# A change to a kernel

A Trainium2 kernel in raw Bass. Each change is traced through the code before it is run; then its result is given, and at the end why.

## The inputs

From the reference program:

~~~python
D_MODEL = 1024
BATCH = 1
SEQ = 1024
DEPTH = 1
DEC_BATCH = 8
DEC_SEQ = 4
PAST_LEN = 2048
PAGE_SIZE = 128
N_HEADS = 8
N_KV_HEADS = 2
HEAD_DIM = 64
Q_GROUP = N_HEADS // N_KV_HEADS
WINDOW = 128
ATTN_WIDTH = N_HEADS * HEAD_DIM
KV_WIDTH = N_KV_HEADS * HEAD_DIM
SGU_GROUPS = 4
SGU_WIDTH = D_MODEL // 2
SGU_GROUP_DIM = SGU_WIDTH // SGU_GROUPS
CHUNK = 128
N_GROUPS = 4
EXPERTS_PER_GROUP = 4
N_EXPERTS = N_GROUPS * EXPERTS_PER_GROUP
TOP_K = 2
D_EXPERT = 256
D_IN = ATTN_WIDTH + 2 * KV_WIDTH + 2 * SGU_WIDTH + 2 * D_MODEL
EPS = 1e-6
NEG_INF = -1e30
kernel_name = "hybrid_swa_sink_sgu_hmoe_step"
_drawn_inputs = setup_inputs
def setup_inputs(seed: int = 0) -> dict:
    key = jax.random.key(seed)
    ks = jax.random.split(key, 26)
    def nrm(k, shape, scale):
        return jax.random.normal(k, shape, jnp.float32) * scale
    cache_shape = (DEPTH, DEC_BATCH, WINDOW, N_KV_HEADS, HEAD_DIM)
    return {
        "x_prompt": nrm(ks[0], (BATCH, SEQ, D_MODEL), 1.0),
        "x_sample": nrm(ks[1], (DEC_BATCH, DEC_SEQ, D_MODEL), 1.0),
        "cache_k_win": nrm(ks[2], cache_shape, 1.0),
        "cache_v_win": nrm(ks[3], cache_shape, 1.0),
        "norm1_g": 1.0 + nrm(ks[4], (DEPTH, D_MODEL), 0.02),
        "w_in": nrm(ks[5], (DEPTH, D_MODEL, D_IN), D_MODEL ** -0.5),
        "q_norm_g": 1.0 + nrm(ks[6], (DEPTH, HEAD_DIM), 0.02),
        "k_norm_g": 1.0 + nrm(ks[7], (DEPTH, HEAD_DIM), 0.02),
        "attn_sinks": nrm(ks[8], (DEPTH, N_HEADS), 0.5),
        "ln_v_g": 1.0 + nrm(ks[9], (DEPTH, SGU_WIDTH), 0.02),
        "ln_v_b": nrm(ks[10], (DEPTH, SGU_WIDTH), 0.02),
        "w_spatial": nrm(ks[11], (DEPTH, SGU_GROUPS, CHUNK, CHUNK), 0.5 * CHUNK ** -0.5),
        "b_spatial": 1.0 + nrm(ks[12], (DEPTH, SGU_GROUPS, CHUNK), 0.1),
        "w_branch_a": nrm(ks[13], (DEPTH, ATTN_WIDTH, D_MODEL), ATTN_WIDTH ** -0.5),
        "w_branch_b": nrm(ks[14], (DEPTH, SGU_WIDTH, D_MODEL), SGU_WIDTH ** -0.5),
        "w_out": nrm(ks[15], (DEPTH, D_MODEL, D_MODEL), D_MODEL ** -0.5),
        "norm2_g": 1.0 + nrm(ks[16], (DEPTH, D_MODEL), 0.02),
        "w_router_group": nrm(ks[17], (DEPTH, D_MODEL, N_GROUPS), D_MODEL ** -0.5),
        "b_router_group": nrm(ks[18], (DEPTH, N_GROUPS), 0.01),
        "w_router_expert": nrm(ks[19], (DEPTH, D_MODEL, N_EXPERTS), D_MODEL ** -0.5),
        "b_router_expert": nrm(ks[20], (DEPTH, N_EXPERTS), 0.01),
        "w_exp_gate": nrm(ks[21], (DEPTH, N_EXPERTS, D_MODEL, D_EXPERT), D_MODEL ** -0.5),
        "w_exp_up": nrm(ks[22], (DEPTH, N_EXPERTS, D_MODEL, D_EXPERT), D_MODEL ** -0.5),
        "w_exp_down": nrm(ks[23], (DEPTH, N_EXPERTS, D_EXPERT, D_MODEL), D_EXPERT ** -0.5),
    }
def setup_inputs(seed=0):
    import zlib
    import numpy as np
    out = dict(_drawn_inputs(seed))
    spreads = {}
    factors = {'q_norm_g': 7.52,
     'k_norm_g': 2.701,
     'attn_sinks': 64.0,
     'ln_v_g': 24.016,
     'ln_v_b': 22.647,
     'b_router_group': 3.91,
     'b_router_expert': 12.592,
     'norm2_g': 3.42}
    for name, (base, spread) in spreads.items():
        noise = np.random.default_rng([zlib.crc32(name.encode()), seed]).standard_normal(out[name].shape)
        drawn = base * np.exp(spread * noise) if base else spread * noise
        out[name] = __import__('jax').numpy.asarray(drawn.astype(out[name].dtype))
    for name, factor in factors.items():
        out[name] = (out[name] * factor).astype(out[name].dtype)
    return out
~~~

## The kernel

This version passes the check below. Parts that the changes do not touch are left out, as marked.

~~~python
import itertools
import math
from contextlib import ExitStack
import concourse.bass as bass
from concourse import mybir
F32 = mybir.dt.float32
F32R = mybir.dt.float32r
I32 = mybir.dt.int32
ALU = mybir.AluOpType
ACT = mybir.ActivationFunctionType
AX_X = mybir.AxisListType.X
P = 128
D = 1024
KD = D // P
# ... lines 15 to 17 left out
NTOK = SEQ + NS
# ... lines 19 to 21 left out
AW = HEADS * HD
KVW = KV * HD
QKV = AW + 2 * KVW
WIN = 128
NP = QKV // P
SG = 4
SW = 512
KE = AW // P
# ... lines 30 to 33 left out
TC = NTOK // 3
HALF = NTOK // 2
# ... lines 36 to 57 left out
DMA = 16
# ... lines 59 to 62 left out
def product(eng, out, lhs, rhs, nk, first=True, last=True):
    for k in range(nk):
        lh, ll = lhs(k)
        rh, rl = rhs(k)
        eng.matmul(out, lh, rh, start=first and k == 0, stop=False)
        eng.matmul(out, lh, rl, start=False, stop=False)
        mm = eng.matmul(out, ll, rh, start=False, stop=last and k == nk - 1)
    return mm
def w_tile(io, c):
    return io["w_tiles"][c].rearrange("p (k c) -> p k c", k=KD)
def bank(psum, n):
    return psum[:, n, :]
def u_bank(psum, c):
    return bank(psum, 2 + c)
class Step:
    def __init__(self, eng, sem):
        self.eng, self.sem, self.n = eng, sem, 0
# ... lines 80 to 83 left out
class Flow:
    def __init__(self, sem, start=2):
        self.sem, self.start = sem, start
    def begin(self, eng):
        eng.sem_inc(self.sem, self.start)
# ... lines 89 to 92 left out
    def wait_alone(self, eng, n, passed):
        eng.wait_ge(self.sem, self.after(n))
        eng.sem_inc(passed, 1)
def attention_phase(nc, io, keep, psum):
    ident, hT, oaT = keep["ident"], (keep["hT_hi"], keep["hT_lo"]), (keep["oaT_hi"], keep["oaT_lo"])
    SK = WIN + NS
    with ExitStack() as ctx:
        def sb(name, shape, dt=F32):
            return ctx.enter_context(nc.sbuf_tensor(name, shape, dt))
        def brief(names_shapes):
            with ExitStack() as short:
                return [short.enter_context(nc.sbuf_tensor(name, shape, F32)) for name, shape in names_shapes]
        def sem(name):
            keep["used"].append(keep["early_semaphores"].enter_context(nc.semaphore("a_" + name)))
            return keep["used"][-1]
        w_hi, w_lo = keep["w_hi"], keep["w_lo"]
        sp_sb, kT, x_norm, h_raw, pT, qT = brief((("sp_sb", [P, 1 + KV, G, 2 * WIN]), ("kT", [P, NT, P]), ("x_norm", [P, D]),
                                                  ("h_raw", [P, 2, 4, P]), ("pT", [P, 2, G, P]), ("qT", [P, G, P])))
        _, pT_spread = brief((("ahead_of_pT", [P, SG * NTOK + 2 * KD * P]), ("pT_spread", [P, SPREAD])))
# ... lines 112 to 117 stand in the diff
        z, _ = brief((("z_qkv", [P, AW + KVW]), ("behind_z", [P, G * KV * HD])))
        qT_spread = sb("qT_spread", [P, SPREAD])
# ... lines 120 to 123 left out
        w_raw, x_in = brief((("qkv_w_raw", [P, 2, KD, P]), ("x_in", [P, 2, D])))
        ln_g, ln_b = sb("ln_g", [P, SG, P]), sb("ln_b", [P, SG, P])
        vs, act_v = sb("vs", [P, 2, SW]), sb("act_v", [P, 2, SW])
# ... lines 127 to 131 left out
        vs_raw = [w_raw[:, 0], x_in[:, 1, :].rearrange("p (k c) -> p k c", k=KD), x_in[:, 0, :].rearrange("p (k c) -> p k c", k=KD),
# ... lines 133 to 171 left out
        w_in = [sem(f"w_in_{c}") for c in range(NP)]
# ... lines 173 to 193 left out
        k_cache_in, v_cache_in = sem("k_cache_in"), sem("v_cache_in")
        vs_in, vs_hi_made, vs_lo_made = [sem(f"vs_in_{c}") for c in range(4)], sem("vs_hi_made"), sem("vs_lo_made")
# ... lines 196 to 202 stand in the diff
        mixed, mix_added, mix_ready, vs_stored = sem("v_mixed"), sem("v_mix_added"), sem("v_mix_ready"), sem("v_vs_stored")
        spT_made, spT_copied, so_made, so_copied = sem("spT_made"), sem("spT_copied"), sem("so_made"), sem("so_copied")
# ... lines 205 to 210 stand in the diff
            return 2 * t + (1 if t < PT else 2)
        def q_count(t):
# ... lines 213 to 218 left out
        block = ctx.enter_context(nc.Block())
        @block.sync
        def _(sp):
# ... lines 222 to 227 left out
            def load_xT(t):
                if t == 2:
                    sp.wait_ge(first_turned, 1)
                if t >= 3:
                    sp.wait_ge(h_scaled, 2 * (t - 1))
                sp.dma_start(xT_tile[t % 2][:, :, 0:rows(t)], io["xT"][:, :, toks(t)]).then_inc(xT_came[t % 2], DMA)
            load_x(0)
            sp.dma_start(small[:, :], io["small"]).then_inc(small_in, DMA)
            for n, c in enumerate(W_ORDER):
# ... lines 237 to 247 stand in the diff
                if t >= 3:
                    store_h(t - 2)
            for cached, new in (("cache_k", "new_k_s"), ("cache_v", "new_v_s")):
                sp.dma_start(io[new][0, :, 0:WIN - DEC_T], io[cached][0, :, DEC_T:WIN]).then_inc(kv_stored, DMA)
            def load_vs(c):
                sp.dma_start(vs_raw[c], w_tile(io, OFF_VS // P + c)).then_inc(vs_in[c], DMA)
# ... lines 254 to 267 left out
            sp.wait_ge(k_out_made, 1)
            sp.dma_start(io["new_k_p"][0, 0].rearrange("s k d -> s (k d)"),
# ... lines 270 to 279 stand in the diff
            sp.wait_ge(zeroed, 1)
# ... lines 281 to 287 stand in the diff
                sp.dma_start(io["new_v_s"][0, b, WIN - DEC_T:WIN].rearrange("s k d -> s (k d)"),
                             v_ring[b * DEC_T:(b + 1) * DEC_T, PT % 4, :]).then_inc(kv_stored, DMA)
            sp.wait_ge(k_out_made, 2)
            for b in range(DEC_B):
                sp.dma_start(io["new_k_s"][0, b, WIN - DEC_T:WIN].rearrange("s k d -> s (k d)"),
# ... lines 293 to 298 stand in the diff
            sp.wait_ge(kv_stored, DMA * (3 + 2 * DEC_B))
            sp.wait_ge(vs_made, NT)
# ... lines 301 to 304 left out
        def _(pool):
# ... lines 306 to 320 left out
            def h_low(t):
                for half in range(2):
                    pool.wait_ge(h_hi_made, 2 * t + half + 1)
                    ks = slice(4 * half, 4 * half + 4)
                    pool.tensor_tensor(hT[1][:, ks, toks(t)], h_raw[:, half, :, 0:rows(t)],
                                       hT[0][:, ks, toks(t)].bitcast(F32), ALU.subtract).then_inc(h_lo_made, 1)
# ... lines 327 to 394 left out
        def _(act):
# ... lines 396 to 450 left out
            def probs(t, gp):
                u = 2 * t + gp
                k0 = block_keys(t)
# ... lines 454 to 476 left out
            for n, c in enumerate(W_ORDER):
                act.wait_ge(w_in[c], DMA)
                act.activation(w_hi[:, :, c * P:(c + 1) * P], raw[c], ACT.Copy).then_inc(w_hi_made, 1)
# ... lines 480 to 484 left out
            def vs_high(c):
                act.wait_ge(vs_in[c], DMA)
                act.wait_ge(q_made, NT)
                act.activation(w_hi[:, :, c * P:(c + 1) * P], vs_raw[c], ACT.Copy).then_inc(vs_hi_made, 1)
# ... lines 489 to 523 left out
            def gelu(t):
                n = rows(t)
                act.wait_ge(v_made, t + 1)
# ... lines 527 to 533 stand in the diff
                act.activation(s_scores[kv], s_scores[kv], ACT.Exp, bias=ntop[:, kv, 0:1], accum_out=den[:, kv, 0:1])
                ins = act.activation(sink_e[:, kv, 0:1], s_sinks[:, kv:kv + 1], ACT.Exp, bias=ntop[:, kv, 0:1])
# ... lines 536 to 538 left out
            act.wait_ge(so_made, 1)
            act.wait_ge(first_in, DMA)
            act.activation(first_u[1][:, :, :], first_u[0][:, :, :], ACT.Copy).then_inc(first_hi_made, 1)
# ... lines 542 to 546 left out
        def _(pe):
# ... lines 548 to 576 left out
            def project_kv(t):
# ... lines 578 to 582 left out
                product(pe, bank(psum, 1)[0:n, 0:QKV - AW], lambda k: (hT[0][:, k, toks(t)], hT[1][:, k, toks(t)]),
                        lambda k: (w_hi[:, k, AW:], w_lo[:, k, AW:]), KD).then_inc(kv_made, 1)
# ... lines 585 to 618 left out
            def scores(t, gp):
                u = 2 * t + gp
                k0 = block_keys(t)
# ... lines 622 to 641 left out
            def values(t, gp):
# ... lines 643 to 647 left out
                first = block_keys(t) // WIN
# ... lines 649 to 684 left out
            def sample_values():
# ... lines 686 to 688 left out
                for kv in range(KV):
                    d = slice(kv * HD, (kv + 1) * HD)
# ... lines 691 to 693 left out
                mm.then_inc(so_made, 1)
            def sample_o_turn():
                pe.wait_ge(so_copied, 1)
                flat = o_sb[:, :, :, :].rearrange("p g k d -> p (g k d)")
                for c in range(KE):
                    mm = pe.transpose(bank(psum, 4)[:, c * P:c * P + NS], flat[0:NS, c * P:(c + 1) * P], ident[0:NS, 0:NS])
                mm.then_inc(oT_made, 1)
# ... lines 701 to 708 stand in the diff
                    pe.wait_ge(kT_copied, NT)
                else:
                    pe.wait_ge(v_gelu, t - 1)
                mm = product(pe, bank(psum, t % 2)[0:n, :], lambda k: (hT[0][:, h + k, toks(t)], hT[1][:, h + k, toks(t)]),
                             lambda k: (w_hi[:, h + k, 0:SW], w_lo[:, h + k, 0:SW]), KD // 2, first=half == 0, last=half == 1)
# ... lines 714 to 778 left out
            sample_o_turn()
            for t in range(3, NT):
# ... lines 781 to 793 stand in the diff
            def mean_square(t):
                n = rows(t)
# ... lines 796 to 798 left out
            def first_h_scale():
                dve.wait_ge(first_turned, 1)
                for half in range(2):
                    ks = slice(4 * half, 4 * half + 4)
                    dve.tensor_tensor(h_raw[:, half, :, :], bank(psum, 6 + half).rearrange("p (k c) -> p k c", k=4),
                                      g1[:, ks].unsqueeze(2).broadcast_to([P, 4, P]), ALU.mult).then_inc(h_scaled, 1)
# ... lines 805 to 848 left out
            def mask_scores(t, gp):
                u = 2 * t + gp
                k0 = block_keys(t)
# ... lines 852 to 864 left out
            def copy_pT(t, gp):
# ... lines 866 to 869 left out
                first = block_keys(t) // WIN
                dve.tensor_copy(pT[:, first:, :, :].rearrange("p a g c -> p (a g c)"),
                                psum[:, 6 + first:8, :].rearrange("p a c -> p (a c)")).then_inc(pT_copied, 1)
# ... lines 873 to 885 left out
            def oa_low(t):
                dve.wait_ge(oa_hi_made, t + 1)
                src = o_n if t < PT else bank(psum, 4)
                dve.tensor_tensor(oaT[1][:, :, toks(t)],
                                  src.rearrange("p (k c) -> p k c", k=KE)[:, :, 0:rows(t)],
                                  oaT[0][:, :, toks(t)].bitcast(F32), ALU.subtract).then_inc(oa_lo_made, 1)
# ... lines 892 to 895 left out
            for half in range(2):
                ks = slice(4 * half, 4 * half + 4)
                for n, c in enumerate(W_ORDER[0:KV_TILES]):
                    dve.wait_ge(w_hi_made, n + 1)
                    dve.tensor_tensor(w_lo[:, ks, c * P:(c + 1) * P], raw[c][:, ks],
                                      w_hi[:, ks, c * P:(c + 1) * P].bitcast(F32), ALU.subtract).then_inc(kv_lo_made, 1)
                dve.wait_ge(h_hi_made, half + 1)
                dve.tensor_tensor(hT[1][:, ks, toks(0)], h_raw[:, half, :, :], hT[0][:, ks, toks(0)].bitcast(F32),
                                  ALU.subtract).then_inc(h_lo_made, 1)
            for n, c in enumerate(W_ORDER):
                if n >= KV_TILES:
                    if n == NP - 2:
                        mean_square(1)
                    dve.wait_ge(w_hi_made, n + 1)
# ... lines 910 to 919 stand in the diff
                dve.tensor_scalar(spread(qT_spread), bank(psum, 4).rearrange("p (g n) -> p g n", g=G)[:, :, 0:NS]
                                  .rearrange("p g (b t) -> p b g t", b=DEC_B), qk_gain[:, 0:1], None,
# ... lines 922 to 928 left out
            for s in range(1, NT):
# ... lines 930 to 952 left out
                    q_squares(s)
# ... lines 954 to 965 stand in the diff
                out, sums = mixT[:, :, toks(t)], bank(psum, 6 + t % 2).rearrange("p (h i) -> p h i", h=SG)[:, :, 0:n]
# ... lines 967 to 971 left out
            def v_normalise(t):
# ... lines 973 to 981 left out
                dve.tensor_scalar(a, a, mean_var[0:n, 0:1], rstd_v[0:n, 0:1], ALU.subtract, ALU.mult).then_inc(v_norm, 1)
# ... lines 983 to 1004 left out
            dve.wait_ge(so_made, 1)
# ... lines 1006 to 1014 left out
            dve.tensor_tensor(first_u[2][:, :, :], first_u[0][:, :, :], first_u[1][:, :, :].bitcast(F32),
                              ALU.subtract).then_inc(first_lo_made, 1)
# ... lines 1017 to 1024 left out
def dense_phase(nc, io, keep, psum):
    hT, oaT, obT = (keep["hT_hi"], keep["hT_lo"]), (keep["oaT_hi"], keep["oaT_lo"]), (keep["obT_hi"], keep["obT_lo"])
    behind, arena, mixT, first_u = [keep["behind_" + name] for name in ("obT_hi", "obT_lo")], keep["arena"], keep["mixT"], keep["first_u"]
    rounded, h_raw, oa_raw = keep["arena_rounded"], keep["hT_lo_raw"], keep["oaT_lo_raw"]
    UNITS = [(q, slice(c * TC, (c + 1) * TC)) for q in range(KE - 1) for c in range(3)]
    UNITS += [(KE - 1, slice(c * HC, (c + 1) * HC)) for c in (2, 3, 0, 1)]
    US = len(UNITS)
    FAR_TOKENS_PASSED = US - 2
    KH = KD // 2
# ... lines 1034 to 1040 left out
    with ExitStack() as ctx:
        def sem(name):
            return keep["semaphores"].enter_context(nc.semaphore("d_" + name))
        def room(at, shape, dt=F32):
            part = (arena if dt == F32 else rounded)[:, at:at + math.prod(shape)]
# ... lines 1046 to 1056 stand in the diff
        S = {"S1": room(2 * NTOK, [KH, P]), "S2": room(2 * NTOK + KH * P, [KH, P]),
             "S3": room(S34, [KH, P]), "S4": room(S34 + KH * P, [KH, P])}
        flat_lo = first_u[2][:, :, :].rearrange("p k c -> p (k c)")
        slots = [(flat_lo[:, 0:KH * P], flat_lo[:, KH * P:]), tuple(b[:, KD * P:KD * P + KH * P] for b in behind),
                 tuple(room(U_RAW + i * KH * P, [KH * P], F32R) for i in range(2)),
                 tuple(b[:, 0:KH * P] for b in behind), tuple(b[:, KH * P:KD * P] for b in behind)]
        e1, u2 = room(U_ACT, [2, HC]), room(U_ACT + HALF, [2, HC])
        u3, out = room(3 * NTOK, [2, HC]), room(3 * NTOK + HALF, [2, HC])
        def quarter(k, half):
            return tuple(h[:, k * KH:(k + 1) * KH, half * HALF:(half + 1) * HALF] for h in hT)
        def oa_half(n):
            return tuple(o[:, :, :].rearrange("p k n -> p (k n)")[:, n * KH * HALF:(n + 1) * KH * HALF]
                         .rearrange("p (k n) -> p k n", k=KH) for o in oaT)
        T = {1: oa_half(0), 2: oa_half(1), 3: tuple(room(T3_AT + i * KH * HALF, [KH, HALF], F32R) for i in range(2)), 4: quarter(0, 1)}
        T_raw = {1: oa_raw[:, 0:KH * HALF].rearrange("p (k n) -> p k n", k=KH), 2: oa_raw[:, KH * HALF:].rearrange("p (k n) -> p k n", k=KH),
                 3: room(T3_AT + KH * HALF, [KH, HALF]), 4: h_raw[:, 0:KH, HALF:]}
        T_lent = {1: keep["oaT_hi_raw"][:, 0:KH * HALF].rearrange("p (k n) -> p k n", k=KH), 3: room(T3_AT, [KH, HALF]),
                  4: keep["hT_hi_raw"][:, 0:KH, HALF:]}
        MOVING = (quarter(0, 0), T[2], T[3], quarter(1, 0), T[1], T[4], quarter(1, 1))
        X_BANKS = (0, 1, 5, 6, 7, 2, 3, 4)
        sig_in_room = [room(T3_AT + r * NTOK, [NTOK]) for r in range(4)]
        part = [room(U_ACT + r * NTOK, [NTOK]) for r in range(2)]
        FIRST_O = 3296, 4832
# ... lines 1080 to 1087 stand in the diff
        b_in = [sem(f"b_in_{n}") for n in range(4)]
        w_in = [sem("w_in_even"), sem("w_in_odd")]
        s_made, w_hi, w_lo, m_made = sem("s_made"), sem("w_hi"), sem("w_lo"), sem("m_made")
# ... lines 1091 to 1096 left out
        block = ctx.enter_context(nc.Block())
# ... lines 1098 to 1136 left out
        def _(sp):
            def load_u(q):
                if q >= 2:
                    wait(sp, uw_lo, q - 2)
                    wait(sp, uw_hi, q - 2)
                sp.dma_start(u_from[q % 2][:, :, :], w_tile(io, NP + q)).then_inc(uw_in[q], DMA)
# ... lines 1143 to 1151 left out
            def load_weights(n):
                sp.wait_ge(w_lo, 7 * (n - 1) if n - 2 < TURNS else GATES + 4 * (n - 1 - TURNS))
                for h in range(2):
                    load_half(n, h)
            def store(n, count, rows_half, tokens_half, buf, done):
                ab, j = turn(n)
                sp.wait_ge(sg_made, 8 * n + count)
                sp.dma_start(io["sig"][ab, j + PAIRS * rows_half, :, tokens_half * HALF:(tokens_half + 1) * HALF],
                             buf[:, :, :].rearrange("p a c -> p (a c)")).then_inc(done, DMA)
            def load_sig(v):
# ... lines 1162 to 1167 left out
                else:
                    sp.wait_ge(multiplied, 3 * (v - 3))
# ... lines 1170 to 1176 stand in the diff
            load_u(2)
            for used in keep["used"]:
                sp.sem_clear(used)
            load_u(3)
            sp.wait_ge(uw_lo, 2)
            load_half(0, 0)
            sp.wait_ge(u_made, 9)
            load_half(0, 1)
            sp.wait_ge(u_made, FAR_TOKENS_PASSED)
# ... lines 1186 to 1207 left out
        def _(pool):
            def ob_low(u):
                q, where = UNITS[u]
                pool.wait_ge(ob_hi, u + 1)
                pool.tensor_tensor(obT[1][:, q, where], ob[:, u % 2, 0:where.stop - where.start], obT[0][:, q, where].bitcast(F32),
                                   ALU.subtract).then_inc(ob_lo, 1)
# ... lines 1214 to 1221 left out
        def _(act):
            def u_high(q):
                act.wait_ge(uw_in[q], DMA)
                if q >= 2:
                    act.wait_ge(u_made, 3 * (q - 1))
                act.activation(u_split[q % 2][0][:, :, :], u_from[q % 2][:, :, :], ACT.Copy).then_inc(uw_hi, 1)
            def u_step(u):
                q, where = UNITS[u]
                n, b = where.stop - where.start, u % 2
                act.wait_ge(u_made, u + 1)
                wait(act, ob_made, u - 1)
                act.activation(u_act[:, b, 0:n], of_u(u), ACT.Gelu_apprx_tanh).then_inc(u_gelu, 1)
                act.wait_ge(ob_made, u + 1)
                act.activation(obT[0][:, q, where], ob[:, b, 0:n], ACT.Copy).then_inc(ob_hi, 1)
            def t_high(n, piece):
                ks = slice(2 * piece, 2 * piece + 2)
                act.wait_ge(t_raw[n - 1], piece + 1)
                act.activation(T[n][0][:, ks], T_raw[n][:, ks], ACT.Copy).then_inc(t_hi[n - 1], 1)
            def high(g):
# ... lines 1241 to 1243 left out
                act.activation(slot(g)[0], source(g), ACT.Copy).then_inc(w_hi, 1)
# ... lines 1245 to 1255 left out
            def h2_high(d):
                act.wait_ge(h2_summed, d + 1)
                act.activation(hT[0][:, d, :], h_raw[:, d, :], ACT.Copy).then_inc(h2_hi, 1)
            for u in range(US):
# ... lines 1260 to 1268 left out
                if u == 8:
                    act.wait_ge(u_made, 9)
# ... lines 1271 to 1274 left out
            act.wait_ge(uw_lo, 3)
            high(2)
            act.wait_ge(u_made, US)
            high(3)
            act.wait_ge(ob_made, US)
# ... lines 1280 to 1284 left out
            for v in range(BRANCHES):
# ... lines 1286 to 1290 left out
                if v == KD + 4:
                    act.wait_ge(out_in, DMA)
                    act.wait_ge(w_lo, GATES + KD + 4)
# ... lines 1294 to 1296 left out
            for c in range(3):
                act.wait_ge(last_summed, c + 1)
                act.activation(hT[0][:, KD - 1, wide(c)], h_raw[:, KD - 1, wide(c)], ACT.Copy).then_inc(last_hi, 1)
        @block.tensor
        def _(pe):
            def u_product(u):
                q, where = UNITS[u]
                if u in (3, 6, 9):
# ... lines 1305 to 1313 stand in the diff
            def gate_product(g):
# ... lines 1315 to 1317 left out
                pe.wait_ge(w_hi, g + 1)
                pe.wait_ge(w_lo, g + 1)
# ... lines 1320 to 1322 left out
                for c in range(2):
# ... lines 1324 to 1329 left out
                    elif g == 2:
                        pe.wait_ge(u_gelu, US)
                    product(pe, x_of(g, c), lambda k: (hi[:, k, :], lo[:, k, :]),
                            lambda k: (mh[:, k, cols(c)], ml[:, k, cols(c)]), KH).then_inc(m_made, 1)
            def branch_product(v):
# ... lines 1335 to 1337 left out
                pe.wait_ge(w_hi, GATES + v + 1)
                pe.wait_ge(w_lo, GATES + v + 1)
                if ab == 0:
                    pe.wait_ge(oa_in, 2 * DMA)
                for c in range(3):
                    p = 3 * v + c
                    wait(pe, multiplied, p - len(Y_BANKS) + 1)
                    if p < len(Y_BANKS):
# ... lines 1346 to 1352 stand in the diff
            for v in range(BRANCHES):
                branch_product(v)
            pe.wait_ge(out_hi, 2)
            for k in range(FIRST_K):
                pe.wait_ge(h2_lo, k + 1)
                for c in range(3):
                    product(pe, bank(psum, 5 + c)[:, 0:TC], lambda _: (first_o[0][:, k, :], first_o[1][:, k, :]),
                            lambda _: (hT[0][:, k, wide(c)], hT[1][:, k, wide(c)]), 1, k == 0, False)
        @block.vector
        def _(dve):
            t = Step(dve, t_step)
            def u_low(q):
                raw, (hi, lo) = u_from[q % 2], u_split[q % 2]
                dve.wait_ge(uw_hi, q)
                dve.tensor_tensor(lo[:, :, :], raw[:, :, :], hi[:, :, :].bitcast(F32), ALU.subtract).then_inc(uw_lo, 1)
            def u_step(u):
                q, where = UNITS[u]
                n, b = where.stop - where.start, u % 2
                dve.wait_ge(u_gelu, u + 1)
                wait(dve, ob_lo, u - 1)
                dve.tensor_tensor(ob[:, b, 0:n], u_act[:, b, 0:n], mixT[:, q, where], ALU.mult).then_inc(ob_made, 1)
            def pieces(a, piece):
                return tuple(x[:, 2 * piece:2 * piece + 2].bitcast(F32) for x in a)
            def first_sums(piece):
                ks = slice(2 * piece, 2 * piece + 2)
# ... lines 1378 to 1380 left out
                dve.tensor_tensor(T_raw[3][:, ks], b22, b12, ALU.subtract).then_inc(t_raw[2], 1)
                dve.wait_ge(b_in[2], DMA)
                dve.wait_ge(t_raw[2], piece + 1)
                dve.tensor_tensor(T_raw[1][:, ks], b12, b11, ALU.subtract).then_inc(t_raw[0], 1)
            def second_sum(piece):
                ks = slice(2 * piece, 2 * piece + 2)
                dve.wait_ge(t_raw[0], piece + 1)
                dve.tensor_tensor(T_raw[2][:, ks], T_lent[3][:, ks], T_raw[1][:, ks], ALU.subtract).then_inc(t_raw[1], 1)
            def fourth_sum(piece):
                ks = slice(2 * piece, 2 * piece + 2)
                raw, (h2, l2) = T_raw[4][:, ks], pieces(T[2], piece)
                dve.wait_ge(u_made, FAR_TOKENS_PASSED)
# ... lines 1393 to 1395 left out
                dve.tensor_tensor(raw, raw, l2, ALU.subtract).then_inc(t_raw[3], 1)
            def weight_sum(n, name):
# ... lines 1398 to 1401 left out
                if n >= 1:
                    dve.wait_ge(w_lo, 7 * (n - 1) + SUMS.index(name) + 1)
# ... lines 1404 to 1406 left out
            def t_low(n, piece):
                hi, lo = (x[:, 2 * piece:2 * piece + 2] for x in T[n])
                dve.wait_ge(t_hi[n - 1], piece + 1)
                dve.tensor_tensor(lo, T_raw[n][:, 2 * piece:2 * piece + 2], hi.bitcast(F32), ALU.subtract).then_inc(t_lo[n - 1], 1)
            def low(g):
                hi, lo = slot(g)
                dve.wait_ge(w_hi, g + 1)
                dve.tensor_tensor(lo, source(g), hi.bitcast(F32), ALU.subtract).then_inc(w_lo, 1)
# ... lines 1415 to 1444 left out
            def h2_low(d):
                dve.wait_ge(h2_hi, d + 1)
                dve.tensor_tensor(hT[1][:, d, :], h_raw[:, d, :], hT[0][:, d, :].bitcast(F32), ALU.subtract).then_inc(h2_lo, 1)
# ... lines 1448 to 1471 left out
            dve.wait_ge(ob_lo, US)
# ... lines 1473 to 1481 left out
            for v in range(BRANCHES):
# ... lines 1483 to 1492 left out
                if v == KD + 4:
                    dve.wait_ge(out_hi, 1)
                    dve.wait_ge(w_lo, GATES + KD + 4)
                    dve.tensor_tensor(first_o[1], first_o_raw, first_o[0].bitcast(F32), ALU.subtract).then_inc(out_hi, 1)
            for c in range(3):
                dve.wait_ge(last_hi, c + 1)
                dve.tensor_tensor(hT[1][:, KD - 1, wide(c)], h_raw[:, KD - 1, wide(c)], hT[0][:, KD - 1, wide(c)].bitcast(F32), ALU.subtract).then_inc(last_lo, 1)
def routing_constants(nc, stack):
    def sb(name, shape, dt=F32):
        return stack.enter_context(nc.sbuf_tensor("c_" + name, shape, dt))
# ... lines 1503 to 1508 left out
def merge_moe_phase(nc, io, keep, psum):
    hT, ident, y = (keep["hT_hi"], keep["hT_lo"]), keep["ident"], keep["y"]
# ... lines 1511 to 1515 left out
    KH = KD // 2
    HD2 = D // 2
    RING = 4
    with ExitStack() as ctx:
        def sb(name, shape, dt=F32):
            return ctx.enter_context(nc.sbuf_tensor(name, shape, dt))
        def sem(name):
            return keep["semaphores"].enter_context(nc.semaphore("x_" + name))
# ... lines 1524 to 1528 left out
        def brief_sb(name, shape, dt=F32):
            return merging.enter_context(nc.sbuf_tensor(name, shape, dt))
        w_raw = brief_sb("o_w_raw", [P, 2, KD, P])
        w_hi, w_lo = brief_sb("o_w_hi", [P, 2, KD, P], F32R), brief_sb("o_w_lo", [P, 2, KD, P], F32R)
# ... lines 1533 to 1547 left out
        def brief(shape, dt=F32):
            n = math.prod(shape)
            at = routed_floats[0]
            routed_floats[0] += n
            part = token_room[:, at:at + n]
            if dt != F32:
                part = part.bitcast(dt)
            names = "abcd"[0:len(shape)]
            return part.rearrange(f"p ({' '.join(names)}) -> p {' '.join(names)}", **dict(zip(names, shape)))
# ... lines 1557 to 1559 left out
        before, g_exp = brief([NE, NT + 1]), brief([NT, NG])
# ... lines 1561 to 1637 left out
        def first(s):
# ... lines 1639 to 1715 left out
        def _(pool):
# ... lines 1717 to 1767 left out
            def last(used):
# ... lines 1769 to 1794 left out
        def _(act):
# ... lines 1796 to 1811 left out
            def up_high(n, half):
                buf, ks = (n % 2 if isinstance(n, int) else bass.ds(n % 2, 1)), slice(half * KH, (half + 1) * KH)
# ... lines 1814 to 1881 left out
            def last(used):
# ... lines 1883 to 1899 left out
        def _(pe):
# ... lines 1901 to 1967 left out
            def token_turn(s, r):
                pe.wait_ge(gathered[r], times(s, r))
                for half in range(2):
                    xT_lo_made.wait(pe, 2 * s - 2 + half)
                    for k in range(KH):
                        ks = slice((half * KH + k) * P, (half * KH + k + 1) * P)
# ... lines 1974 to 2056 left out
        def _(dve):
# ... lines 2058 to 2085 left out
            def up_low(n, half):
                buf, ks = (n % 2 if isinstance(n, int) else bass.ds(n % 2, 1)), slice(half * KH, (half + 1) * KH)
# ... lines 2088 to 2120 left out
            last = bank(psum, 7).rearrange("p (t c) -> p t c", c=P)
            dve.tensor_copy(y[:, ACT_TILES:PT, chunk(KD - 1)], last[:, 0:PT - ACT_TILES]).then_inc(last_kept, 1)
            dve.tensor_copy(y[0:NS, PT, chunk(KD - 1)], last[0:NS, PT - ACT_TILES]).then_inc(y_rest, 1)
# ... lines 2124 to 2136 left out
            def down_low(n):
                buf = n % 2 if isinstance(n, int) else bass.ds(n % 2, 1)
                dn_hi_made.wait(dve, n)
                dve.tensor_tensor(dn_lo[:, buf], dn_raw[:, buf], dn_hi[:, buf].bitcast(F32), ALU.subtract).then_inc(dn_lo_made.sem, 1)
# ... lines 2141 to 2179 left out
            dve.tensor_tensor(g_exp[:, :, :], logits[:, :, 0:NG], over_last(top5[:, :, 0], NG), ALU.subtract).then_inc(g_shifted, 1)
# ... lines 2181 to 2194 left out
            dve.scalar_tensor_tensor(slot_lo[:, :, :], slot_hi[:, :, :], -WHOLE, slot[:, :, :], ALU.add,
                                     ALU.subtract).then_inc(slot_found, 1)
# ... lines 2197 to 2222 left out
            def tokens_low(s, j):
                for half in range(2):
                    xT_hi_made.wait(dve, 2 * s + half)
                    ks = slice(half * KH, (half + 1) * KH)
                    dve.tensor_tensor(xT_lo[:, j, ks, :].rearrange("p k c -> p (k c)"), bank(psum, half),
                                      xT_hi[:, j, ks, :].rearrange("p k c -> p (k c)").bitcast(F32),
                                      ALU.subtract).then_inc(xT_lo_made.sem, 1)
# ... lines 2230 to 2251 left out
            def hidden_low(s):
                hidT_hi_made.wait(dve, s)
                dve.tensor_tensor(hidT_lo[:, :, :].rearrange("p k c -> p (k c)"), bank(psum, 4)[:, 0:DE],
                                  hidT_hi[:, :, :].rearrange("p k c -> p (k c)").bitcast(F32), ALU.subtract).then_inc(hidT_lo_made.sem, 1)
# ... lines 2256 to 2278 left out
            def last(used):
                down_made.wait(dve, used - 1)
                dve.tensor_copy(last_out[:, HD2:], bank(psum, 6)).then_inc(last_half_made, 1)
            over_steps(dve, step, last)
def hybrid_layer(nc, io):
    with ExitStack() as ctx:
        def sb(stack, name, shape, dt=F32):
            return stack.enter_context(nc.sbuf_tensor(name, shape, dt))
# ... lines 2287 to 2292 stand in the diff
        keep["slot_wr"] = sb(ctx, "slot_wr", [P, 2, PLANNED])
        keep["lg"] = sb(ctx, "lg", [P, NT, NR])
        with ExitStack() as dense:
# ... lines 2296 to 2300 left out
            with ExitStack() as branches:
                with ExitStack() as short:
                    for name in ("oaT_hi", "oaT_lo"):
                        keep[name + "_raw"] = sb(short, name + "_raw", [P, KE * NTOK])
                for name in ("oaT_hi", "oaT_lo"):
                    keep[name] = sb(branches, name, [P, KE, NTOK], F32R)
# ... lines 2307 to 2313 left out
                    keep["arena"] = sb(short, "arena", [P, ARENA])
# ... lines 2315 to 2320 left out
            room = dense.enter_context(nc.sbuf_tensor("room", [P, KD * NTOK], F32, side="right"))
# ... lines 2322 to 2331 left out
            for name in ("gu_in", "dn_in"):
                keep[name] = [ctx.enter_context(nc.semaphore(f"{name}_{j}")) for j in range(2)]
            for name in ("stored", "hn_stored"):
                keep[name] = ctx.enter_context(nc.semaphore(name))
# ... lines 2336 to 2381 left out
    io = {}
# ... lines 2383 to 2386 left out
        io[name] = nc.dram_tensor("out_" + name, shape, F32, kind="ExternalOutput").ap()
# ... lines 2388 to 2391 left out
        io[name] = nc.dram_tensor(name, (P, KE * NTOK), F32, kind="Internal").ap()
# ... lines 2393 to 2397 left out
~~~

## The check

Each version is built for the chip and then run in the instruction-level simulator with its race detector on. The run must end, and the outputs must be finite and agree with the reference within bounds. A version can fail by a data race, a semaphore race, a deadlock, NaN or inf, wrong values, a read of memory that it has not written, or a refusal by the build. The simulator fills memory that was never written with NaN and refuses most reads of bytes that still belong to an earlier tile. The race detector takes semaphore waits and drains, with what follows from them, as order. Queue order serves between TensorE's matmuls and transposes, except in the row-tile case below; on another engine it does not order a compute instruction's write after an earlier compute instruction's read, whatever the distance. It also counts as data races, when nothing orders them, two engines on one PSUM bank and 32-partition quadrant, reads included; two matmuls from different row tiles of one tiling mode into one bank and quadrant; and two Pool instructions in which different Q7 cores both read or both write the same 16 partitions, the cores being counted from each operand's start partition. A wait on an engine's compute instruction covers its earlier compute instructions. Most reads of SBUF or PSUM bytes last written under another tensor's name are refused, padding included.

## Change 1, to the kernel above

~~~diff
--- before.py
+++ after.py
@@ -112,6 +112,7 @@
         keep["mixT"] = mixT = keep["mixing"].enter_context(nc.sbuf_tensor("mixT", [P, SG, NTOK], F32))
         keep["first_u"] = first_u = [keep["mixing"].enter_context(nc.sbuf_tensor("first_u" + part, [P, KD, P], dt))
                                      for part, dt in (("_raw", F32), ("_hi", F32R), ("_lo", F32R))]
+        keep["u_next"], = brief((("u_next", [P, KD, P]),))
         sb("qT_room", [P, G * P])
         s_sb, p_sb = sp_sb[:, 0], sp_sb[:, 1:]
         rT, o_n = (sp_sb[:, 0, 2 * n:2 * n + 2, :].rearrange("p g c -> p (g c)") for n in range(2))
@@ -196,7 +197,6 @@
         late_made, spread_zeroed, sq_spread = sem("late_made"), sem("spread_zeroed"), sem("sq_spread")
         ss_made, ss_ready, sp_made = sem("ss_made"), sem("ss_ready"), sem("sp_made")
         v_const_in, zeroed, blocks_in = sem("v_const_in"), sem("v_zeroed"), sem("v_blocks_in")
-        first_made = sem("v_first_made")
         first_in, first_hi_made, first_lo_made = sem("v_first_in"), sem("v_first_hi_made"), sem("v_first_lo_made")
         v_made, v_gelu, v_stats, v_rstd, v_norm, v_gain, vs_made = (
             sem("v_made"), sem("v_gelu"), sem("v_stats"), sem("v_rstd"), sem("v_norm"), sem("v_gain"), sem("v_vs_made"))
@@ -205,6 +205,9 @@
         W_ORDER = [*range(AW // P, NP), *range(AW // P)]
         KT_AT = QKV - AW
         KV_TILES = NP - AW // P
+        VS_TILES = SW // P
+        def vs_used(c):
+            return VS_TILES + c + 1
         def scores_bank():
             return psum[:, 2:4, :].rearrange("p a (b c) -> p (a b) c", c=2 * WIN)
         def k_count(t):
@@ -237,11 +240,11 @@
                 if n == NP - 2:
                     load_x(1)
                 sp.dma_start(raw[c], w_tile(io, c)).then_inc(w_in[c], DMA)
-            load_xT(1)
             def store_h(t):
                 sp.wait_ge(h_scaled, 2 * (t + 1))
                 sp.dma_start(io["h"][:, :, toks(t)], h_raw[:, :, :, 0:rows(t)].rearrange("p a k c -> p (a k) c")).then_inc(h_stored, DMA)
             store_h(0)
+            load_xT(1)
             for t in range(2, NT):
                 load_x(t)
                 load_xT(t)
@@ -270,10 +273,10 @@
                          k_out[:, :, :].rearrange("p k d -> p (k d)")).then_inc(k_out_stored, DMA)
             sp.wait_ge(z_copied, k_count(PT - 1))
             sp.dma_start(io["new_v_p"][0, 0].rearrange("s k d -> s (k d)"), v_ring[:, (PT - 1) % 4, :]).then_inc(kv_stored, DMA)
-            sp.wait_ge(vs_lo_made, 1)
+            sp.wait_ge(vs_lo_made, vs_used(0))
             for out, name in ((ln_g, "ln_v_g"), (ln_b, "ln_v_b")):
                 sp.dma_start(out[:, :, :], io[name][0].rearrange("(h c) -> h c", h=SG).partition_broadcast(P)).then_inc(v_const_in, DMA)
-            sp.wait_ge(vs_lo_made, 2)
+            sp.wait_ge(vs_lo_made, vs_used(1))
             sp.dma_start(w_mixT[:, :, :], io["w_mixT"]).then_inc(v_const_in, DMA)
             sp.dma_start(b_mix[:, :, :], io["b_spatial"][0].partition_broadcast(P)).then_inc(v_const_in, DMA)
             sp.dma_start(b_mix_s[:, :, :], io["b_spatial"][0, :, 0:DEC_T].partition_broadcast(P)).then_inc(v_const_in, DMA)
@@ -281,7 +284,7 @@
             for b in range(DEC_B):
                 part = slice(b * DEC_T, (b + 1) * DEC_T)
                 sp.dma_start(w_mixT_s[part, :, part], io["w_mixT"][0:DEC_T, :, 0:DEC_T]).then_inc(blocks_in, DMA)
-            sp.wait_ge(vs_lo_made, 4)
+            sp.wait_ge(vs_lo_made, vs_used(3))
             sp.dma_start(v_cache, io["cache_vs"].rearrange("p (b c) -> p b c", b=DEC_B)).then_inc(v_cache_in, DMA)
             sp.wait_ge(z_copied, 2 * NT)
             for b in range(DEC_B):
@@ -293,6 +296,8 @@
                              k_out[b * DEC_T:(b + 1) * DEC_T, :, :].rearrange("p k d -> p (k d)")).then_inc(kv_stored, DMA)
             sp.wait_ge(ss_made, 1)
             sp.dma_start(first_u[0][:, :, :], w_tile(io, NP)).then_inc(first_in, DMA)
+            sp.wait_ge(so_made, 1)
+            sp.dma_start(keep["u_next"][:, :, :], w_tile(io, NP + 1)).then_inc(keep["u1_in"], DMA)
             sp.wait_ge(oa_lo_made, NT)
             for o, name in zip(oaT, ("oa_hi", "oa_lo")):
                 sp.dma_start(io[name], o[:, :, :].rearrange("p k n -> p (k n)").bitcast(F32)).then_inc(oa_stored, DMA)
@@ -527,7 +532,7 @@
                 if t >= 2:
                     act.wait_ge(v_gain, t - 1)
                 else:
-                    act.wait_ge(vs_lo_made, 3)
+                    act.wait_ge(vs_lo_made, vs_used(2))
                 act.activation(act_v[0:n, t % 2, :], bank(psum, t % 2)[0:n, :], ACT.Gelu_apprx_tanh).then_inc(v_gelu, 1)
             act.wait_ge(ss_ready, 1)
             for kv in range(KV):
@@ -701,8 +706,8 @@
             def v_product(t, half):
                 n, h = rows(t), half * (KD // 2)
                 if t == 0:
-                    pe.wait_ge(vs_hi_made, 4)
-                    pe.wait_ge(vs_lo_made, 4)
+                    pe.wait_ge(vs_hi_made, VS_TILES)
+                    pe.wait_ge(vs_lo_made, (half + 1) * VS_TILES)
                     pe.wait_ge(z_copied, 2 * NT)
                     pe.wait_ge(rT_copied, PT)
                 elif t == 1:
@@ -781,13 +786,17 @@
                 for half in range(2):
                     v_product(t, half)
                 mix(t - 1)
+            def first_u_product(c, k0, k1):
+                where = slice(c * TC, (c + 1) * TC)
+                return product(pe, u_bank(psum, c)[:, 0:TC], lambda k: (first_u[1][:, k0 + k, :], first_u[2][:, k0 + k, :]),
+                               lambda k: (hT[0][:, k0 + k, where], hT[1][:, k0 + k, where]), k1 - k0, first=k0 == 0, last=k1 == KD)
             pe.wait_ge(first_hi_made, 1)
             pe.wait_ge(first_lo_made, 1)
             pe.wait_ge(spT_copied, 1)
-            product(pe, u_bank(psum, 0)[:, 0:TC], lambda k: (first_u[1][:, k, :], first_u[2][:, k, :]),
-                    lambda k: (hT[0][:, k, 0:TC], hT[1][:, k, 0:TC]), KD).then_inc(first_made, 1)
-            pe.wait_ge(first_made, 1)
+            first_u_product(0, 0, KD).then_inc(keep["u_made"], 1)
+            first_u_product(1, 0, 3)
             mix(PT)
+            first_u_product(1, 3, KD).then_inc(keep["u_made"], 1)
         @block.vector
         def _(dve):
             step = Step(dve, dve_step)
@@ -910,10 +919,11 @@
                     dve.tensor_tensor(w_lo[:, :, c * P:(c + 1) * P], raw[c],
                                       w_hi[:, :, c * P:(c + 1) * P].bitcast(F32), ALU.subtract).then_inc(q_lo_made, 1)
             dve.wait_ge(masks_made, 1)
-            def vs_low(c):
+            def vs_low(c, half):
+                ks = slice(half * (KD // 2), (half + 1) * (KD // 2))
                 dve.wait_ge(vs_hi_made, c + 1)
-                dve.tensor_tensor(w_lo[:, :, c * P:(c + 1) * P], vs_raw[c],
-                                  w_hi[:, :, c * P:(c + 1) * P].bitcast(F32), ALU.subtract).then_inc(vs_lo_made, 1)
+                dve.tensor_tensor(w_lo[:, ks, c * P:(c + 1) * P], vs_raw[c][:, ks],
+                                  w_hi[:, ks, c * P:(c + 1) * P].bitcast(F32), ALU.subtract).then_inc(vs_lo_made, 1)
             def spread_q():
                 dve.wait_ge(spread_zeroed, 1)
                 dve.wait_ge(qT_copied, 2 * PT + 1)
@@ -954,12 +964,13 @@
                 copy_kT(s)
                 if s == PT:
                     spread_q()
-                    vs_low(0)
+                    vs_low(0, 0)
                 o_scale(done)
-            vs_low(1)
-            vs_low(2)
+            for c in range(1, VS_TILES):
+                vs_low(c, 0)
+            for c in range(VS_TILES):
+                vs_low(c, 1)
             oa_low(PT - 1)
-            vs_low(3)
             def add_bias(t):
                 n = rows(t)
                 dve.wait_ge(mixed, t + 1)
@@ -1046,11 +1057,11 @@
             names = "abcd"[0:len(shape)]
             return part.rearrange(f"p ({' '.join(names)}) -> p {' '.join(names)}", **dict(zip(names, shape)))
         MIX, FIRST_U = 0, SG * NTOK
-        T3_AT = FIRST_U + 3 * KD * P
-        U_RAW = T3_AT + 2 * KH * HALF
-        U_ACT = U_RAW + KD * P
+        U_RAW = FIRST_U + 3 * KD * P
+        T3_AT = U_RAW + KD * P
+        U_ACT = T3_AT + 2 * KH * HALF
         S34 = U_ACT + 4 * TC
-        u_raw, u_act, ob = room(U_RAW, [KD, P]), room(U_ACT, [2, TC]), room(U_ACT + 2 * TC, [2, TC])
+        u_raw, u_act, ob = keep["u_next"], room(U_ACT, [2, TC]), room(U_ACT + 2 * TC, [2, TC])
         u_split = [first_u[1:], [b[:, 0:KD * P].rearrange("p (k c) -> p k c", k=KD) for b in behind]]
         u_from = [first_u[0], u_raw]
         W = [room(FIRST_U, [2, 2, KH, P]), room(MIX, [2, 2, KH, P])]
@@ -1080,8 +1091,9 @@
         first_o = [room(at, [KD, P], F32R) for at in FIRST_O]
         first_o_raw = room(2 * NTOK, [KD, P])
         keep["first_o"] = first_o
-        uw_in = [sem(f"uw_in_{q}") for q in range(KE)]
-        uw_hi, uw_lo, u_made, u_gelu, ob_made, ob_hi, ob_lo = (sem("uw_hi"), sem("uw_lo"), sem("u_made"), sem("u_gelu"), sem("ob_made"),
+        uw_in = [keep["u1_in"] if q == 1 else sem(f"uw_in_{q}") for q in range(KE)]
+        u_made = keep["u_made"]
+        uw_hi, uw_lo, u_gelu, ob_made, ob_hi, ob_lo = (sem("uw_hi"), sem("uw_lo"), sem("u_gelu"), sem("ob_made"),
                                                                sem("ob_hi"), sem("ob_lo"))
         t_step, t_raw, t_hi, t_lo = (sem("t_step"), [sem(f"t{n}_raw") for n in range(1, 5)], [sem(f"t{n}_hi") for n in range(1, 5)],
                                      [sem(f"t{n}_lo") for n in range(1, 5)])
@@ -1170,7 +1182,6 @@
                 sp.dma_start(sig_in_room[v % 4], io["sig"][ab, d]).then_inc(sig_in[v % 4], DMA)
             def load_tokens(n, to, k, half):
                 sp.dma_start(to, io["h"][:, k * KH:(k + 1) * KH, half * HALF:(half + 1) * HALF]).then_inc(b_in[n], DMA)
-            load_u(1)
             load_tokens(0, T_raw[1], 0, 1)
             load_tokens(1, T_lent[3], 1, 1)
             load_tokens(2, T_lent[1], 0, 0)
@@ -1305,9 +1316,6 @@
                     pe.wait_ge(uw_hi, q)
                     pe.wait_ge(uw_lo, q)
                 wait(pe, u_gelu, u - 2)
-                if u == 0:
-                    pe.sem_inc(u_made, 1)
-                    return
                 hi, lo = u_split[q % 2]
                 product(pe, of_u(u), lambda k: (hi[:, k, :], lo[:, k, :]), lambda k: (hT[0][:, k, where], hT[1][:, k, where]),
                         KD).then_inc(u_made, 1)
@@ -1346,7 +1354,7 @@
                         pe.wait_ge(x_taken, taken(GATES - 3 if p < 2 else GATES - 1, 1))
                     product(pe, bank(psum, Y_BANKS[p % len(Y_BANKS)])[:, 0:TC], lambda k: (hi[:, k, :], lo[:, k, :]),
                             lambda k: (src[0][:, k, wide(c)], src[1][:, k, wide(c)]), KE).then_inc(m_made, 1)
-            for u in range(US):
+            for u in range(2, US):
                 u_product(u)
             for g in range(GATES):
                 gate_product(g)
@@ -2287,6 +2295,8 @@
         ctx.enter_context(nc.allow_non_contiguous_dma(reason="small per-row constants"))
         psum = ctx.enter_context(nc.psum_tensor("psum", [P, 8, 512], F32))
         keep = {"ident": sb(ctx, "ident", [P, P]), "semaphores": ctx}
+        for name in ("u_made", "u1_in"):
+            keep[name] = ctx.enter_context(nc.semaphore(name))
         for name in ("gather_at", "scatter_at"):
             keep[name] = sb(ctx, name, [P, PLANNED], I32)
         keep["step_plan"] = sb(ctx, "step_plan", [P, 2, PLANNED + 1], I32)
~~~

### Trace

1. Hunks in order.
- `u_next` [P,8,128] is allocated by `brief` right after `first_u` and stored in `keep`.
- `first_made` goes; `VS_TILES` = 4 and `vs_used(c)` = c+5 arrive.
- SP issues `store_h(0)` before `load_xT(1)`.
- SP and ACT waits on `vs_lo_made` change: 1, 2, 4 and 3 become 5, 6, 8 and 7.
- SP loads weight tile NP+1 into `u_next` after `so_made`, incrementing `u1_in`.
- `v_product(0, half)` waits for 4, then 8.
- PE makes units 0 and 1 in PSUM banks 2 and 3 in the attention phase, with `mix(PT)` between pieces of unit 1, incrementing `u_made`.
- `vs_low` works by k halves, and `oa_low(PT - 1)` moves behind all eight.
- The arena swaps `U_RAW` and `T3_AT`, and `u_raw` becomes `u_next`.
- Dense takes `u_made` and `u1_in` from `keep`. `load_u(1)` and the `u == 0` stub go, and the PE loop starts at 2.
- Two semaphores are opened in the outer stack.

2. Where does `u_next` lie, in floats from the start of `mixT`? `mixT` is 4*1056 = 4224 and `first_u` is 3*1024, so `u_next` is 7296..8320. New `U_RAW` = 4224+3072 = 7296, the same place if the arena starts where `mixT` does. The match of `FIRST_U` with `first_u` implies that.

3. Who else owns those bytes in attention? The first `brief` gives `sp_sb` 3072, `kT` up to 4224, `x_norm` 5248, `h_raw` 6272, `pT` 7296 and `qT` 7296..7808. `qT_room` reserves 512 floats there. `z_qkv` (640) starts at 7808, and `qT_spread` starts there too. `SPREAD` is unprinted. The `spread` target for 8 sequences, 4 heads and 32 columns needs at least 1024, and `pT_spread` at 6272 would then end at 7296 or later. `u_next` thus covers `qT`, the first 512 floats of `z` and of `qT_spread`, and whatever of `pT_spread` lies beyond 7296.

4. Can the new DMA overwrite a live one? It waits `sp.wait_ge(so_made, 1)`. That increment sits on the last matmul of `sample_values`, and a wait on an engine's compute instruction covers its earlier compute instructions. Every `scores` matmul reading `qT` and the sample scores reading `qT_spread` feed the values. DVE's write of `qT_spread` in `spread_q` precedes those scores. The Pool zeroing is tied by `dve.wait_ge(spread_zeroed, 1)`. The readers of `z` were already bound to finish before `qT_spread` replaced it. `k_out_made` at 2 was also waited earlier on SP. No printed access to this range follows `so_made`.

5. Is `u_next` read under the right name? It is written by DMA as `u_next` and read in dense through `u_from[1] = keep["u_next"]`, the same handle. `u_high(1)` waits `uw_in[1]`, which is `u1_in`, at 16. The only DMA on `u1_in` adds 16, so the data has landed. `load_u(3)` writes it again after `wait(sp, uw_lo, 1)` and `wait(sp, uw_hi, 1)`, covering both readers of q = 1. Slot 2 takes the bytes at `high(2)` after `act.wait_ge(uw_lo, 3)`, when q = 3 is split. Its reads go through `rounded`, written by `high` and `low`. That closes the handover.

6. Arena sums. `T3_AT` = 8320, two pieces of 4*528 = 2112 end at 12544, and `U_ACT` = 12544 as before. `sig_in_room` takes 4*1056 = 4224 from 8320, ending at 12544. W[0] is 4224..6272, `flat_lo` 6272..7296, and `FIRST_O` ends at 5856. `T_lent[3]` is loaded early at 8320..10432, clear of `u_next`, so q = 1 weights survive that load. The old T3 range would have hit them, and the swap removes that.

7. `vs_lo_made` by hand. DVE issues (0,0) at s = PT, then (1,0), (2,0), (3,0), then (0,1) to (3,1), giving 1 to 8. Tile c is fully read at 5+c = `vs_used(c)`. `ln_g` and `ln_b` replace tile 0's raw at 5, `w_mixT` tile 1's at 6, `act_v` tile 2's at 7 and `v_cache` waits 8. `v_product(0,0)` reads k 0..3, complete at 4; half 1 reads k 4..7, complete at 8. Is `vs`, over `w_raw[:, 1]`, safe? It is written after `gelu(0)`, behind `v_made`, behind the wait for 8. Any wait on this semaphore in unprinted Pool lines cannot be checked.

8. Does a later threshold deadlock? SP now waits for 5 before `ln_v_g`. Reaching 5 needs `vs_hi_made` 4 and `vs_in[3]`. The printed lines from `k_out_made` onward contain no `load_vs`, so its calls likely precede this wait. `vs_high` waits only `vs_in` and `q_made`. `oa_low(PT - 1)` moves later, yet the first `v_product` used to need it through the count of 4 and needs less now. DVE's loop reads none of the SP constants loaded behind this wait in the printed lines. No cycle appears.

9. Does overwriting `w_lo` in the new order meet q readers? `vs_high` waits `q_made` at NT, and `vs_low` waits `vs_hi_made`, so the q matmuls are complete.

10. `store_h(0)` ahead of `load_xT(1)`: it waits `h_scaled` 2, made by `first_h_scale` after `first_turned` on tile 0 alone. Tile 1's `xT` is not needed for it. `load_x(1)` was issued earlier, so `mean_square(1)` is served. No hang follows.

11. PSUM bank 3. Unit 1 starts there after `spT_copied`, and also after `sample_o_turn`, which waits `so_copied`. Score readers of banks 2 and 3 lie before the probabilities that fed those transposes. The exact banks of spT and so are unprinted. `mix(PT)` uses bank 6, so its start flag clears no `has_written` bit of bank 3; the PSUM page of the Trainium skill limits that clear to the output's bank. `start` is true only at k0 = 0, k = 0, and pieces 0..2 and 3..7 cover eight k. Columns are 0..351 and 352..703.

12. Dense counts. `u_made` enters at 2, and units 2.. bring it to 3.., so ACT's `u + 1` waits hold. `u_high(2)` waits 3, so `first_u[1]` stays until unit 2 completes. Unit 3 waits `uw_hi` 1 and `u_gelu` 1, so its bank is bank 2, read by gelu 0. That three-bank rotation puts unit 1 in bank 3, agreeing with the new product. Neither new semaphore is in `used`, so the clears miss them. Removing the `first_made` self-wait loses nothing, since the increment is now on the last matmul.

13. Weighing. No printed line yields a fault. The riskiest new access is the early DMA into `u_next` over `qT`, `z` and `qT_spread`, closed by `sp.wait_ge(so_made, 1)`. What remains is unprinted: `SPREAD`, late bank 3 readers and other `vs_lo_made` waits. The forecast is a pass.

Verdict before the run: it passes the check (chance of passing: 77 in 100).

### Result

The version passed the check.

## Why change 1 passed

A near version read memory that it had not written, or went out of bounds:

~~~text
RuntimeError: Attempt to read data for sbuf tensor arena (id: 72) accessed memory that's potentially conflicting with
  - u_next (line 104, 
~~~

From that version to this one:

~~~diff
--- before.py
+++ after.py
@@ -1062,5 +1062,5 @@
         U_ACT = T3_AT + 2 * KH * HALF
         S34 = U_ACT + 4 * TC
-        u_raw, u_act, ob = room(U_RAW, [KD, P]), room(U_ACT, [2, TC]), room(U_ACT + 2 * TC, [2, TC])
+        u_raw, u_act, ob = keep["u_next"], room(U_ACT, [2, TC]), room(U_ACT + 2 * TC, [2, TC])
         u_split = [first_u[1:], [b[:, 0:KD * P].rearrange("p (k c) -> p k c", k=KD) for b in behind]]
         u_from = [first_u[0], u_raw]
~~~

The weakest point is `u_next` passing from the attention phase to the dense phase. SP fills it with `sp.dma_start(keep["u_next"][:, :, :], w_tile(io, NP + 1)).then_inc(keep["u1_in"], DMA)`. The dense phase lays its arena over the same bytes: `U_RAW = FIRST_U + 3 * KD * P` = 4224 + 3072 = 7296, where `u_next` starts.

The deciding line is `u_raw, u_act, ob = keep["u_next"], ...`. ScalarE's split and VectorE's subtraction for q = 1 therefore read under the name that the DMA wrote. `load_u(3)` also writes through that name.

The near version had `room(U_RAW, [KD, P])`, an arena view, and this is the only differing line. Its run was refused while reading `arena` over bytes of `u_next`. The first such reader is likely `u_high(1)`; the message does not name the instruction. The rule is the check's: most reads of bytes last written under another tensor's name are refused.

Two more lines hold the contents. `sp.wait_ge(so_made, 1)` puts the load after the sample value matmuls, and so after the scores that read `qT` and `qT_spread`. The swap to `T3_AT = U_RAW + KD * P` = 8320 keeps the early token load into `T_lent[3]` (8320 to 10432) off the weights.

On a chip. No chip run of this version is shown, and a pass in the simulator leaves that open.

The trace in hindsight. The forecast was right. Step 5 decided it: the same handle is used for write and read, with `u1_in` at 16. Step 6 closes the overlap with `T_lent[3]`, and step 4 closes the attention readers. 

Step 2 inferred the arena's start; the message confirms that `arena` and `u_next` share bytes. Step 3 only bounded `SPREAD` from below. Step 4's claim about readers of `z`, step 7's unseen waits on `vs_lo_made`, step 11's banks for `spT` and the sample output, and step 12's bank rotation rested on left-out lines. The pass settles, for the simulator, that none of these doubts ends in a race, a hang or a refused read.

To carry over. When a load moves into an earlier phase, into bytes that a later phase covers with one large tensor, check that the later readers use the handle that the load wrote. Check also that the wait before the load covers the old readers, and that no other early load of the later phase lands on those bytes.
